# Earlier splitting of the first three dense feed-forward weight halves, overlapped with the mLSTM output projection, and per-chunk interleaving of the normalise and xp split

A Trainium2 kernel in raw Bass, reviewed for correctness before it was run.

## The reference

~~~python
import math
import jax, jax.numpy as jnp
from jax import lax
import numpy as np
D_MODEL = 1024
BATCH = 1
SEQ = 256
DEPTH = 2
DEC_BATCH = 8
DEC_SEQ = 4
PAST_LEN = 1024
PAGE_SIZE = 128
N_A_LAYERS = DEPTH // 2
N_B_LAYERS = DEPTH - N_A_LAYERS
N_DENSE = (DEPTH + 1) // 2
N_MOE = DEPTH // 2
A_HEADS = 8
A_DQK = D_MODEL // (2 * A_HEADS)
A_DV = D_MODEL // A_HEADS
A_CHUNK = 64
GATE_CAP = 15.0
A_PROJ = A_HEADS * (2 * A_DQK + 2 * A_DV + 2)
B_HEADS = 8
Q_LORA = 384
KV_LORA = 256
NOPE_DIM = 128
ROPE_DIM = 64
B_DV = 128
ROPE_THETA = 10000.0
Q_BLOCK = 128
SOFTMAX_SCALE = (NOPE_DIM + ROPE_DIM) ** -0.5
D_FF = 2752
N_EXPERTS = 8
TOP_K = 2
D_FF_EXPERT = 3584
EPS = 1e-6
kernel_name = "yoco_mlstm_mla_moe_step"
def rms_norm(x, g):
    xf = x.astype(jnp.float32)
    y = xf * lax.rsqrt(jnp.mean(xf * xf, axis=-1, keepdims=True) + EPS)
    return (y * g.astype(jnp.float32)).astype(x.dtype)
def rope(x, pos):
    half = ROPE_DIM // 2
    inv = ROPE_THETA ** (-jnp.arange(half, dtype=jnp.float32) / half)
    ang = pos.astype(jnp.float32)[:, None] * inv[None, :]
    shape = (ang.shape[0],) + (1,) * (x.ndim - 3) + (half,)
    cos, sin = jnp.cos(ang).reshape(shape), jnp.sin(ang).reshape(shape)
    x1 = x[..., :half].astype(jnp.float32)
    x2 = x[..., half:].astype(jnp.float32)
    return jnp.concatenate([x1 * cos - x2 * sin, x2 * cos + x1 * sin], axis=-1).astype(x.dtype)
def _mlstm_chunk(carry, inp):
    C, n, m = carry
    q, k, v, li, lf = inp
    L = q.shape[1]
    a = jnp.swapaxes(jnp.cumsum(lf, axis=1), 1, 2)
    li = jnp.swapaxes(li, 1, 2)
    causal = jnp.tril(jnp.ones((L, L), dtype=bool))
    d = jnp.where(causal, a[..., :, None] - a[..., None, :] + li[..., None, :], -jnp.inf)
    inter = a + m[..., None]
    m_t = jnp.maximum(inter, jnp.max(d, axis=-1))
    w = jnp.exp(d - m_t[..., None]) * jnp.einsum('bthk,bshk->bhts', q, k)
    e_inter = jnp.exp(inter - m_t)
    num = jnp.einsum('bhts,bshv->bthv', w, v) + jnp.einsum('bht,bthk,bhkv->bthv', e_inter, q, C)
    den = jnp.sum(w, axis=-1) + e_inter * jnp.einsum('bthk,bhk->bht', q, n)
    h = num / jnp.swapaxes(jnp.maximum(jnp.abs(den), jnp.exp(-m_t)), 1, 2)[..., None]
    m_new = m_t[..., -1]
    e_end = jnp.exp(a[..., -1:] - a + li - m_new[..., None])
    e_carry = jnp.exp(inter[..., -1] - m_new)
    C_new = e_carry[..., None, None] * C + jnp.einsum('bhs,bshk,bshv->bhkv', e_end, k, v)
    n_new = e_carry[..., None] * n + jnp.einsum('bhs,bshk->bhk', e_end, k)
    return (C_new, n_new, m_new), h
def mlstm_recurrence(q, k, v, logi, logf, C0, n0, m0):
    B, T = q.shape[:2]
    L = math.gcd(T, A_CHUNK)
    nc = T // L
    def chunks(x):
        return jnp.moveaxis(x.astype(jnp.float32).reshape((B, nc, L) + x.shape[2:]), 1, 0)
    q = q.astype(jnp.float32) * (A_DQK ** -0.5)
    carry0 = (C0.astype(jnp.float32), n0.astype(jnp.float32), m0.astype(jnp.float32))
    (C, n, m), h = lax.scan(_mlstm_chunk, carry0, (chunks(q), chunks(k), chunks(v), chunks(logi), chunks(logf)))
    h = jnp.moveaxis(h, 0, 1).reshape(B, T, A_HEADS, A_DV)
    return h, C, n, m
def mlstm_layer(x, C0, n0, m0, g_norm, w_in, b_gate, g_head, w_out):
    B, T, _ = x.shape
    xn = rms_norm(x, g_norm)
    proj = xn @ w_in
    hq, hv = A_HEADS * A_DQK, A_HEADS * A_DV
    q, k, v, o, gates = jnp.split(proj, [hq, 2 * hq, 2 * hq + hv, 2 * hq + 2 * hv], axis=-1)
    q = q.reshape(B, T, A_HEADS, A_DQK)
    k = k.reshape(B, T, A_HEADS, A_DQK)
    v = v.reshape(B, T, A_HEADS, A_DV)
    gates = gates.astype(jnp.float32) + b_gate.astype(jnp.float32)
    gates = GATE_CAP * jnp.tanh(gates / GATE_CAP)
    logi = gates[..., :A_HEADS]
    logf = jax.nn.log_sigmoid(gates[..., A_HEADS:])
    h, C, n, m = mlstm_recurrence(q, k, v, logi, logf, C0, n0, m0)
    h = rms_norm(h.astype(x.dtype), g_head).reshape(B, T, hv)
    y = (jax.nn.sigmoid(o) * h) @ w_out
    return y, C, n, m
def shared_latent_kv(h, pos, g_kv, w_dkv, g_ckv):
    hn = rms_norm(h, g_kv)
    ckv, kr = jnp.split(hn @ w_dkv, [KV_LORA], axis=-1)
    return rms_norm(ckv, g_ckv), rope(kr, pos)
def mla_attend(q_lat, q_rope, ckv, krope, q_pos, k_pos):
    B, T = q_lat.shape[:2]
    qb = math.gcd(T, Q_BLOCK)
    nb = T // qb
    def blocks(a):
        return jnp.moveaxis(a.reshape((B, nb, qb) + a.shape[2:]), 1, 0)
    def one_block(args):
        ql, qr, qp = args
        s = (jnp.einsum('bthc,bsc->bhts', ql, ckv) + jnp.einsum('bthr,bsr->bhts', qr, krope)).astype(jnp.float32) * SOFTMAX_SCALE
        s = jnp.where(k_pos[None, :] <= qp[:, None], s, -jnp.inf)
        p = jax.nn.softmax(s, axis=-1).astype(ckv.dtype)
        return jnp.einsum('bhts,bsc->bthc', p, ckv)
    out = lax.map(one_block, (blocks(q_lat), blocks(q_rope), q_pos.reshape(nb, qb)))
    return jnp.moveaxis(out, 0, 1).reshape(B, T, B_HEADS, KV_LORA)
def mla_layer(x, pos, keys_ckv, keys_krope, k_pos, g_norm, w_dq, g_q, w_uq, w_uk, w_uv, w_o):
    B, T, _ = x.shape
    xn = rms_norm(x, g_norm)
    cq = rms_norm(xn @ w_dq, g_q)
    q = (cq @ w_uq).reshape(B, T, B_HEADS, NOPE_DIM + ROPE_DIM)
    q_nope, q_rope = q[..., :NOPE_DIM], rope(q[..., NOPE_DIM:], pos)
    q_lat = jnp.einsum('bthn,chn->bthc', q_nope, w_uk)
    o_lat = mla_attend(q_lat, q_rope, keys_ckv, keys_krope, pos, k_pos)
    o = jnp.einsum('bthc,chv->bthv', o_lat, w_uv).reshape(B, T, B_HEADS * B_DV)
    return o @ w_o
def dense_swiglu(x, g_norm, w_gate, w_up, w_down):
    xn = rms_norm(x, g_norm)
    return (jax.nn.silu(xn @ w_gate) * (xn @ w_up)) @ w_down
def moe_swiglu(x, g_norm, w_router, w_gate, w_up, w_down):
    xn = rms_norm(x, g_norm)
    logits = (xn @ w_router).astype(jnp.float32)
    top_v, top_i = lax.top_k(logits, TOP_K)
    top_w = jax.nn.softmax(top_v, axis=-1)
    gate = jnp.sum(jax.nn.one_hot(top_i, N_EXPERTS, dtype=jnp.float32) * top_w[..., None], axis=-2).astype(x.dtype)
    y = jnp.zeros_like(x)
    for e in range(N_EXPERTS):
        he = jax.nn.silu(xn @ w_gate[e]) * (xn @ w_up[e])
        y = y + gate[..., e:e + 1] * (he @ w_down[e])
    return y
def run_trunk(x, pos, C_in, n_in, m_in, past_ckv, past_krope, p):
    new_C, new_n, new_m = [], [], []
    ckv_new = krope_new = keys_ckv = keys_krope = k_pos = None
    i_dense = i_moe = 0
    for layer in range(DEPTH):
        if layer < N_A_LAYERS:
            a = layer
            y, C, n, m = mlstm_layer(x, C_in[a], n_in[a], m_in[a], p['g_norm_a'][a], p['w_in_a'][a],
                                     p['b_gate_a'][a], p['g_head_a'][a], p['w_out_a'][a])
            new_C.append(C); new_n.append(n); new_m.append(m)
        else:
            if layer == N_A_LAYERS:
                ckv_new, krope_new = shared_latent_kv(x, pos, p['g_kv'], p['w_dkv'], p['g_ckv'])
                if past_ckv is None:
                    keys_ckv, keys_krope, k_pos = ckv_new, krope_new, pos
                else:
                    keys_ckv = jnp.concatenate([past_ckv, ckv_new], axis=1)
                    keys_krope = jnp.concatenate([past_krope, krope_new], axis=1)
                    k_pos = jnp.concatenate([jnp.arange(past_ckv.shape[1], dtype=jnp.int32), pos])
            b = layer - N_A_LAYERS
            y = mla_layer(x, pos, keys_ckv, keys_krope, k_pos, p['g_norm_b'][b], p['w_dq'][b], p['g_q'][b],
                          p['w_uq'][b], p['w_uk'], p['w_uv'], p['w_o_b'][b])
        x = x + y
        if layer % 2 == 0:
            x = x + dense_swiglu(x, p['g_ffn_d'][i_dense], p['w_gate_d'][i_dense], p['w_up_d'][i_dense], p['w_down_d'][i_dense])
            i_dense += 1
        else:
            x = x + moe_swiglu(x, p['g_ffn_m'][i_moe], p['w_router'][i_moe], p['w_gate_m'][i_moe],
                               p['w_up_m'][i_moe], p['w_down_m'][i_moe])
            i_moe += 1
    return rms_norm(x, p['g_final']), jnp.stack(new_C), jnp.stack(new_n), jnp.stack(new_m), ckv_new, krope_new
def setup_inputs(seed: int = 0) -> dict:
    key = jax.random.key(seed)
    ks = iter(jax.random.split(key, 48))
    def nrm(shape, scale):
        return scale * jax.random.normal(next(ks), shape, jnp.float32)
    def gain(shape):
        return 1.0 + nrm(shape, 0.02)
    n_pages = PAST_LEN // PAGE_SIZE
    n_used = DEC_BATCH * n_pages
    n_phys = n_used + n_used // 4
    perm = jax.random.permutation(next(ks), n_phys)
    page_table = perm[:n_used].reshape(DEC_BATCH, n_pages).astype(jnp.int32)
    forget_bias = jnp.broadcast_to(jnp.linspace(3.0, 6.0, A_HEADS, dtype=jnp.float32), (N_A_LAYERS, A_HEADS))
    b_gate_a = jnp.concatenate([nrm((N_A_LAYERS, A_HEADS), 0.1), forget_bias + nrm((N_A_LAYERS, A_HEADS), 0.1)], axis=-1)
    return {
        "x_prompt": nrm((BATCH, SEQ, D_MODEL), 1.0),
        "x_sample": nrm((DEC_BATCH, DEC_SEQ, D_MODEL), 1.0),
        "state_C": nrm((N_A_LAYERS, DEC_BATCH, A_HEADS, A_DQK, A_DV), 0.5),
        "state_n": nrm((N_A_LAYERS, DEC_BATCH, A_HEADS, A_DQK), 0.5),
        "state_m": nrm((N_A_LAYERS, DEC_BATCH, A_HEADS), 1.0),
        "cache_ckv": nrm((n_phys, PAGE_SIZE, KV_LORA), 1.0),
        "cache_krope": nrm((n_phys, PAGE_SIZE, ROPE_DIM), 1.0),
        "page_table": page_table,
        "g_norm_a": gain((N_A_LAYERS, D_MODEL)),
        "w_in_a": nrm((N_A_LAYERS, D_MODEL, A_PROJ), D_MODEL ** -0.5),
        "b_gate_a": b_gate_a,
        "g_head_a": gain((N_A_LAYERS, A_HEADS, A_DV)),
        "w_out_a": nrm((N_A_LAYERS, A_HEADS * A_DV, D_MODEL), (A_HEADS * A_DV) ** -0.5),
        "g_kv": gain((D_MODEL,)),
        "w_dkv": nrm((D_MODEL, KV_LORA + ROPE_DIM), D_MODEL ** -0.5),
        "g_ckv": gain((KV_LORA,)),
        "w_uk": nrm((KV_LORA, B_HEADS, NOPE_DIM), KV_LORA ** -0.5),
        "w_uv": nrm((KV_LORA, B_HEADS, B_DV), KV_LORA ** -0.5),
        "g_norm_b": gain((N_B_LAYERS, D_MODEL)),
        "w_dq": nrm((N_B_LAYERS, D_MODEL, Q_LORA), D_MODEL ** -0.5),
        "g_q": gain((N_B_LAYERS, Q_LORA)),
        "w_uq": nrm((N_B_LAYERS, Q_LORA, B_HEADS * (NOPE_DIM + ROPE_DIM)), Q_LORA ** -0.5),
        "w_o_b": nrm((N_B_LAYERS, B_HEADS * B_DV, D_MODEL), (B_HEADS * B_DV) ** -0.5),
        "g_ffn_d": gain((N_DENSE, D_MODEL)),
        "w_gate_d": nrm((N_DENSE, D_MODEL, D_FF), D_MODEL ** -0.5),
        "w_up_d": nrm((N_DENSE, D_MODEL, D_FF), D_MODEL ** -0.5),
        "w_down_d": nrm((N_DENSE, D_FF, D_MODEL), D_FF ** -0.5),
        "g_ffn_m": gain((N_MOE, D_MODEL)),
        "w_router": nrm((N_MOE, D_MODEL, N_EXPERTS), D_MODEL ** -0.5),
        "w_gate_m": nrm((N_MOE, N_EXPERTS, D_MODEL, D_FF_EXPERT), D_MODEL ** -0.5),
        "w_up_m": nrm((N_MOE, N_EXPERTS, D_MODEL, D_FF_EXPERT), D_MODEL ** -0.5),
        "w_down_m": nrm((N_MOE, N_EXPERTS, D_FF_EXPERT, D_MODEL), D_FF_EXPERT ** -0.5),
        "g_final": gain((D_MODEL,)),
    }
def reference(x_prompt, x_sample, state_C, state_n, state_m, cache_ckv, cache_krope, page_table,
              g_norm_a, w_in_a, b_gate_a, g_head_a, w_out_a,
              g_kv, w_dkv, g_ckv, w_uk, w_uv,
              g_norm_b, w_dq, g_q, w_uq, w_o_b,
              g_ffn_d, w_gate_d, w_up_d, w_down_d,
              g_ffn_m, w_router, w_gate_m, w_up_m, w_down_m,
              g_final):
    p = dict(g_norm_a=g_norm_a, w_in_a=w_in_a, b_gate_a=b_gate_a, g_head_a=g_head_a, w_out_a=w_out_a,
             g_kv=g_kv, w_dkv=w_dkv, g_ckv=g_ckv, w_uk=w_uk, w_uv=w_uv,
             g_norm_b=g_norm_b, w_dq=w_dq, g_q=g_q, w_uq=w_uq, w_o_b=w_o_b,
             g_ffn_d=g_ffn_d, w_gate_d=w_gate_d, w_up_d=w_up_d, w_down_d=w_down_d,
             g_ffn_m=g_ffn_m, w_router=w_router, w_gate_m=w_gate_m, w_up_m=w_up_m, w_down_m=w_down_m,
             g_final=g_final)
    bp, tp = x_prompt.shape[:2]
    pos_p = jnp.arange(tp, dtype=jnp.int32)
    C0 = jnp.zeros((N_A_LAYERS, bp, A_HEADS, A_DQK, A_DV), jnp.float32)
    n0 = jnp.zeros((N_A_LAYERS, bp, A_HEADS, A_DQK), jnp.float32)
    m0 = jnp.zeros((N_A_LAYERS, bp, A_HEADS), jnp.float32)
    y_prompt, C_prompt, n_prompt, m_prompt, ckv_prompt, krope_prompt = run_trunk(
        x_prompt, pos_p, C0, n0, m0, None, None, p)
    bs, ts = x_sample.shape[:2]
    n_pages = page_table.shape[1]
    past_ckv = cache_ckv[page_table].reshape(bs, n_pages * PAGE_SIZE, KV_LORA)
    past_krope = cache_krope[page_table].reshape(bs, n_pages * PAGE_SIZE, ROPE_DIM)
    pos_s = n_pages * PAGE_SIZE + jnp.arange(ts, dtype=jnp.int32)
    y_sample, C_sample, n_sample, m_sample, ckv_sample, krope_sample = run_trunk(
        x_sample, pos_s, state_C, state_n, state_m, past_ckv, past_krope, p)
    return (y_prompt, y_sample, C_prompt, n_prompt, m_prompt, ckv_prompt, krope_prompt,
            C_sample, n_sample, m_sample, ckv_sample, krope_sample)
_drawn_inputs = setup_inputs
def setup_inputs(seed=0):
    import zlib
    import numpy as np
    out = dict(_drawn_inputs(seed))
    spreads = {}
    factors = {'g_head_a': 2.761,
     'g_kv': 2.849,
     'g_ckv': 2.745,
     'g_norm_b': 4.16,
     'g_q': 3.408,
     'g_final': 8.06,
     'g_ffn_m': 2.766}
    for name, (base, spread) in spreads.items():
        noise = np.random.default_rng([zlib.crc32(name.encode()), seed]).standard_normal(out[name].shape)
        drawn = base * np.exp(spread * noise) if base else spread * noise
        out[name] = __import__('jax').numpy.asarray(drawn.astype(out[name].dtype))
    for name, factor in factors.items():
        out[name] = (out[name] * factor).astype(out[name].dtype)
    return out
~~~

## The kernel before

This version passed the check below.

Parts that the change does not touch are left out, as marked.

~~~python
from contextlib import ExitStack
import concourse.bass as bass
from concourse import mybir
F32 = mybir.dt.float32
I32 = mybir.dt.int32
U32 = mybir.dt.uint32
F32R = mybir.dt.float32r
P = 128
D = 1024
DC = D // P
TP = 256
NB, NS = 8, 4
TS = NB * NS
T = TP + TS
TOK = [(0, P, 0), (P, P, 1), (TP, TS, 2)]
H = 8
HP = H // 2
DK, DV = 64, 128
CAP = 15.0
NOPE, ROPE = 128, 64
CKV = 256
CT = CKV // P
QL = 384
QT = QL // P
SCALE = (NOPE + ROPE) ** -0.5
PAGE = 128
NPG = 8
PAST = NPG * PAGE
BUFS = 3
FF = 2752
FT = (FF + P - 1) // P
FLAST = FF - (FT - 1) * P
E = 8
FE = 3584
CW = 512
CE = FE // CW
KD = CW // P
SLOTS = 7
SLOTW = DC * CW
ARENA = 18368
HALFW = SLOTW // 2
HALVES = 7
STAGES = 3
ORDER = [("gate", 0), ("up", 0)] + [(kind, j + (kind != "down")) for j in range(CE - 1) for kind in ("gate", "up", "down")]
ORDER += [("down", CE - 1)]
IH = 2 * len(ORDER)
EPS = 1e-6
NEG = -1e30
EXTRA = 4
ITEMS = E + EXTRA
GAINS = [("g_norm_a", DC), ("g_head_a", H), ("g_ffn_d", DC), ("g_kv", DC), ("g_norm_b", DC), ("g_ffn_m", DC),
# ... lines 52 to 56 left out
CONSTS = [("ident", P), ("ones", P), ("pmask", P), ("smask", (2 * NB - 1) * NS), ("cos", T), ("sin", T),
          ("rot", ROPE), ("bsel", NB), ("eps", 1), ("one", 1)]
MCONSTS = [("tri", P), ("iota", P), ("eidx", 2 * E), ("kbase", 2 * E), ("valid", 3)]
# ... lines 60 to 67 left out
MAT = 8736
WM = TP + P + TS
ACOLS = WM + HP * P
def build(nc, i, out):
    ALU = mybir.AluOpType
    ACT = mybir.ActivationFunctionType
    AX = mybir.AxisListType
    with ExitStack() as ctx:
        ctx.enter_context(nc.allow_non_contiguous_dma(reason="state vectors and gate biases: a few KiB in all"))
        def sb(name, shape, dt=F32):
            return ctx.enter_context(nc.sbuf_tensor(name, shape, dt))
        def sem(name):
            return ctx.enter_context(nc.semaphore(name))
        with nc.sbuf_tensor("ring", [P, SLOTS, SLOTW], F32) as ring:
# ... lines 82 to 94 left out
        with nc.sbuf_tensor("arena", [P, ARENA], F32) as arena:
            pass
        with nc.sbuf_tensor("ffparts", [P, 2 * (FT + DC) * T], F32R) as ffparts:
# ... lines 98 to 103 left out
        bank = [ctx.enter_context(nc.psum_tensor(f"bank{n}", [P, 512], F32)) for n in range(5)]
        wide = ctx.enter_context(nc.psum_tensor("wide", [P, 3 * 512], F32))
# ... lines 106 to 126 left out
        VX = area(0, 3, H, DV + 1)
# ... lines 128 to 164 left out
        PT = area(9792, 384)
# ... lines 166 to 205 left out
        S = {n: sem(n) for n in names}
# ... lines 207 to 226 left out
        FCH = [(n * CW, min(CW, FF - n * CW)) for n in range((FF + CW - 1) // CW)]
# ... lines 228 to 244 left out
        NPRE = len(chunks)
        CH = {name: n for n, (name, _) in enumerate(chunks)}
# ... lines 247 to 253 left out
        FHALF = []
# ... lines 255 to 261 left out
        FGU = len(FHALF)
# ... lines 263 to 280 left out
        SHARED = 6 + 1 + CE + 2
# ... lines 282 to 293 left out
        def _(pe):
# ... lines 295 to 302 left out
            def out_d():
                if n_gd[0] >= 2:
                    pe.wait_ge(S["gd_free"], n_gd[0] - 1)
                n_gd[0] += 1
                return bank[2 + (n_gd[0] - 1) % 2]
# ... lines 308 to 319 left out
            def split_product(o, a, b, start, stop):
                pe.matmul(o, a[0], b[0], start=start, stop=False)
                pe.matmul(o, a[1], b[0], start=False, stop=False)
                return pe.matmul(o, a[0], b[1], start=False, stop=stop)
            def sum_squares(k, chunks_, sq, first):
                if k:
                    pe.wait_ge(S["std_ready"], k)
                for m in range(chunks_):
                    pe.wait_ge(S["sq_ready"], first + m + 1)
                    ins = pe.matmul(bank[7][:, 0:T], ones, sq[:, m, :], start=(m == 0), stop=(m == chunks_ - 1))
                ins.then_inc(S["ss_full"], 1)
            pe.wait_ge(S["ld_const"], 16)
            pe.wait_ge(S["ld_gain"], 16 * len(GAINS))
            pe.transpose(bank[4][:, 0:GROWS], Dh[0][0:GROWS, 0:P], ident[0:GROWS, 0:GROWS]).then_inc(S["gt_full"], 1)
            pe.wait_ge(S["ld_x"], 48)
# ... lines 335 to 345 left out
            for m in range(HP):
                o = out_d()
                for k in range(DC):
                    if m == 0:
                        pe.wait_ge(S["xn_ready"], k + 1)
                    ins = pe.matmul(o[:, 0:T], w[:, k, m * P:(m + 1) * P], xn[:, k, :], start=(k == 0), stop=(k == DC - 1))
                done_d(ins, "k0" if m == HP - 1 else None)
# ... lines 353 to 407 left out
            ins.then_inc(S["inter_full"], 1)
            pe.wait_ge(S["gd_free"], n_gd[0])
            pe.wait_ge(S["e_ready"], 1)
            pe.wait_ge(S["inter_ready"], 1)
            def scores(h):
# ... lines 413 to 420 left out
                pe.matmul(s[:, TP:TP + P], kk[:, P:TP], qq[:, P:TP], start=True, stop=True)
                pe.matmul(s[0:TS, TP + P:WM], kk[:, TP:T], qq[:, TP:T], start=True, stop=True).then_inc(S["s_full"], 1)
            def attend(h):
                if h:
                    pe.wait_ge(S["h_made"], h)
                pe.matmul(bank[4][:, 0:T], ident[0:H, h:h + 1].to_broadcast([H, P]), rA, start=True,
                          stop=True).then_inc(S["m_full"], 1)
                pe.wait_ge(S["W_made"], h + 1)
                for o, v0, v1, v2 in ((bank[5], VX[:, 0, h, 0:DV], VX[:, 1, h, 0:DV], VX[0:TS, 2, h, 0:DV]),
# ... lines 430 to 465 left out
            for h in range(H):
                pe.wait_ge(S["hsq_ready"], h + 1)
                if h >= 2:
                    pe.wait_ge(S["y_ready"], h - 1)
                pe.matmul(bank[4 + h % 2][:, 0:T], ones, Dh[h % 2][:, 0:T], start=True, stop=True).then_inc(S["hss_full"], 1)
            pe.wait_ge(S["st_free"], n_st)
            for m in range(DC):
# ... lines 473 to 482 left out
            for h in range(FGU):
                pe.wait_ge(S["f_lo"], h + 1)
                w = [fview(wpart[:, h % STAGES, part, :], h) for part in range(2)]
                for q in range((FHALF[h][2] + P - 1) // P):
# ... lines 487 to 489 left out
                    for k in range(DC):
                        if f == 0 and h == 0:
                            pe.wait_ge(S["xp_lo"], k + 1)
                        ins = split_product(o[0:rows, 0:T], [p[:, k, q * P:q * P + rows] for p in w],
                                            [xp[:, part, k, :] for part in range(2)], k == 0, k == DC - 1)
# ... lines 495 to 514 left out
            w = wview("dkv", DC, CKV + ROPE)
            pe.wait_ge(S["xn_ready"], 3 * DC)
            for m in range(CT + 1):
                rows = P if m < CT else ROPE
                o = out_d()
                ins = product(o[0:rows, 0:T], [(w[:, k, m * P:m * P + rows], hn[:, k, :]) for k in range(DC)])
                done_d(ins, "dkv" if m == CT else None)
            pe.wait_ge(S["xn_ready"], 4 * DC)
            arrived("dq")
            w = wview("dq", DC, QL)
            pe.wait_ge(S["gd_free"], GD_CQ)
            pe.matmul(bank[4][0:ROPE, 0:T], c("rot", ROPE), rtmp[0], start=True, stop=True).then_inc(S["rot_full"], 1)
            sum_squares(3, CT, ckvT, 3 * DC)
            pe.wait_ge(S["ckv_ready"], 1)
# ... lines 529 to 561 left out
            def latent_q(h):
                pe.wait_ge(S["ga_free"], ga_q + 2 * (h + 1))
                if h:
                    pe.wait_ge(S["qr_ready"], h)
                pe.matmul(bank[4][0:ROPE, 0:T], c("rot", ROPE), rtmp[h % 2], start=True, stop=True).then_inc(S["rot_full"], 1)
                for k in range(CT):
                    o = out_d()
# ... lines 569 to 575 left out
            pe.wait_ge(S["qr_ready"], H)
            pe.wait_ge(S["gd_free"], n_gd[0])
            units = [(h, q) for h in range(H) for q in range(2)]
            def p_scores(u):
# ... lines 580 to 584 left out
                for k in range(CT):
                    pe.matmul(o, qlat[:, k, h, q * P:(q + 1) * P], ckvT[:, k, 0:keys], start=(k == 0), stop=False)
                pe.matmul(o, qrope[:, h, q * P:(q + 1) * P], krT[:, 0:keys], start=False, stop=True).then_inc(S["sc_full"], 1)
            def p_attend(u):
                h, q = units[u]
# ... lines 590 to 607 left out
            NU = len(units)
# ... lines 609 to 680 left out
            for m in range(DC):
# ... lines 682 to 685 left out
                for k in range(DC):
                    if m == 0:
                        pe.wait_ge(S["gd_free"], heads_out - DC + k + 1)
                    ins = pe.matmul(o[:, 0:T], w[:, k, (m % 4) * P:(m % 4 + 1) * P], xn[:, k, :], start=(k == 0), stop=(k == DC - 1))
                done_d(ins, name if m % 4 == 3 else None)
            sum_squares(5, DC, acc_sq, 3 * DC + CT + QT)
            pe.wait_ge(S["xn_ready"], 5 * DC)
            pe.wait_ge(S["ld_wr"], 16)
            for t0, tn, tt in TOK:
                ins = product(bank[4][0:tn, tt * E:(tt + 1) * E], [(xn[:, k, t0:t0 + tn], wg[:, k, 0:E]) for k in range(DC)])
            ins.then_inc(S["lg_full"], 1)
            for src in (xn, xT):
                for t0, tn, tt in TOK:
                    for half in range(2):
# ... lines 700 to 702 left out
                        done_d(ins)
            pe.wait_ge(S["gd_free"], n_gd[0])
            pe.wait_ge(S["mask_ready"], 1)
            pe.wait_ge(S["ld_gf"], 32)
# ... lines 707 to 729 left out
            def combine(it, tile):
                t0, tn, tt = TOK[tile]
                for half in range(2):
                    n = 2 * tile + half
                    free(it, n)
                    split_product(bank[6 + n % 2][0:tn, :], [ptp[:, part, t0:t0 + tn] for part in range(2)],
                                  [yp[:, part, half * CW:(half + 1) * CW] for part in range(2)],
                                  True, True).then_inc(S["misc_full"], 1)
            with pe.Fori(0, n_items) as it:
                def parts(h, a):
# ... lines 740 to 782 left out
                up(0, lambda: combine(it, 1))
                combine(it, 2)
                for j in range(CE - 1):
                    gate(j + 1, gates if j == 0 else None)
                    turn(j)
                    up(j + 1)
                    down(j)
                turn(CE - 1)
                pe.wait_ge(S["p_made"], it + 2)
                free(it, 14)
                gather(0)
                down(CE - 1)
                free(it, 15)
                gather(1)
            pe.wait_ge(S["y_free"], n_items + 1)
            for tile in range(3):
                combine(n_items, tile)
        @block.vector
        def _(v):
            chain = [0]
            def link(ins):
                chain[0] += 1
                ins.then_inc(S["dchain"], 1)
                v.wait_ge(S["dchain"], chain[0])
            def low(dst, src, high):
                return v.tensor_tensor(dst, src, high.bitcast(F32), ALU.subtract)
            n_gd = [0]
            def in_d():
                n_gd[0] += 1
                v.wait_ge(S["gd_full"], n_gd[0])
                return bank[2 + (n_gd[0] - 1) % 2]
            def free_d(ins):
                ins.then_inc(S["gd_free"], 1)
            def normalise(k, chunks_, src, gname, dst, ready, first=True, every=True):
                if first:
                    v.wait_ge(S["std_ready"], k + 1)
                    link(v.reciprocal(stdv(k), stdv(k)))
                for m in range(chunks_):
                    ins = v.scalar_tensor_tensor(out=dst[:, m, :], in0=src[:, m, :], scalar=gain(gname, m),
                                                 in1=stdv(k), op0=ALU.mult, op1=ALU.mult)
                    if every or m == chunks_ - 1:
                        ins.then_inc(S[ready], 1)
            v.wait_ge(S["gt_full"], 1)
            v.tensor_copy(gT[:, :], bank[4][:, 0:GROWS]).then_inc(S["gt_ready"], 1)
            v.wait_ge(S["ld_tiny"], 32)
            v.tensor_scalar(tiny[:, 2:4], tiny[:, 0:2], 1.0 / CAP, None, ALU.mult).then_inc(S["bg_ready"], 1)
            for m in range(DC):
                v.wait_ge(S["x_full"], m + 1)
                v.tensor_copy(xT[:, m, :], bank[m % 2][:, 0:T]).then_inc(S["x_ready"], 1)
            v.wait_ge(S["gt_ready"], 1)
            normalise(0, DC, xT, "g_norm_a", xn, "xn_ready")
            link(v.memset(VX[:, :, :, DV:DV + 1], 1.0))
            link(v.memset(uT[:, :, :], 0.0))
            link(v.memset(rZ[:, :], 0.0))
            for m in range(HP):
                o = in_d()
                free_d(v.tensor_copy(kT[:, m, :], o[:, 0:T]))
            v.wait_ge(S["lf_ready"], 1)
            m0 = tiny[:, 8:16]
            link(v.tensor_scalar(rU, rU, CAP, None, ALU.mult))
            link(v.tensor_scalar(rE, rE, -1.0, None, ALU.mult))
            link(v.tensor_tensor_scan(rA[:, 0:TP], rE[:, 0:TP], rZ[:, 0:TP], 0.0, ALU.add, ALU.add))
            def step(row, t):
                return row[:, TP:T].rearrange("p (b s) -> p b s", s=NS)[:, :, t]
            link(v.tensor_copy(step(rA, 0), step(rE, 0)))
            for t in range(1, NS):
                link(v.tensor_tensor(step(rA, t), step(rA, t - 1), step(rE, t), ALU.add))
            link(v.tensor_tensor(rU, rU, rA, ALU.subtract))
            link(v.tensor_tensor_scan(rM[:, 0:TP], rU[:, 0:TP], rU[:, 0:TP], 0.0, ALU.max, ALU.max))
            link(v.tensor_tensor(step(rM, 0), m0, step(rU, 0), ALU.max))
            for t in range(1, NS):
                link(v.tensor_tensor(step(rM, t), step(rM, t - 1), step(rU, t), ALU.max))
            link(v.tensor_scalar(rE[:, 0:TP], rU[:, 0:TP], rM[:, TP - 1:TP], None, ALU.subtract))
            for t in range(NS):
# ... lines 857 to 927 left out
            n_st = 0
            for g in range(HP):
                n_st += 1
                v.wait_ge(S["st_full"], n_st)
                v.tensor_copy(Cp[:, 2 * g:2 * g + 2, :],
                              bank[(n_st - 1) % 4][0:DK, 0:258].rearrange("p (a b) -> p a b", a=2)).then_inc(S["st_free"], 1)
            def mask_keys(b):
                v.tensor_scalar(kmb[b % 2], Ke[0:TS, 2, :], c("bsel", TS)[:, b:b + 1], None, ALU.mult).then_inc(S["kd_made"], 1)
            v.wait_ge(S["gd_free"], n_gd[0])
            mask_keys(0)
            mask_keys(1)
            for b in range(NB):
                for g in range(2):
                    n_st += 1
                    v.wait_ge(S["st_full"], n_st)
                    o = bank[(n_st - 1) % 4]
                    for jj in range(2):
                        j = 2 * g + jj
                        ins = v.scalar_tensor_tensor(out=Ce[:, j, b, :], in0=Ce[:, j, b, :],
                                                     scalar=eC[:, j * NB + b:j * NB + b + 1],
                                                     in1=o[:, jj * 129:jj * 129 + 129], op0=ALU.mult, op1=ALU.add)
                    ins.then_inc(S["st_free"], 1)
                if b + 2 < NB:
                    mask_keys(b + 2)
            for h in range(H):
                v.wait_ge(S["hstd_ready"], h + 1)
                link(v.reciprocal(den, bank[4 + h % 2][:, 0:T]))
                link(v.scalar_tensor_tensor(out=xn[:, h, :], in0=xn[:, h, :], scalar=gain("g_head_a", h), in1=den,
                                            op0=ALU.mult, op1=ALU.mult))
                v.tensor_tensor(oT[:, h, :], oT[:, h, :], xn[:, h, :], ALU.mult).then_inc(S["y_ready"], 1)
            def add_residual(m):
                o = in_d()
                free_d(v.tensor_tensor(xT[:, m, :], xT[:, m, :], o[:, 0:T], ALU.add))
            for m in range(DC):
                add_residual(m)
            normalise(1, DC, xT, "g_ffn_d", xn, "xn_ready")
            v.wait_ge(S["stored"], 16 * STORES_A)
            for m in range(DC):
                v.wait_ge(S["xp_hi"], m + 1)
                low(xp[:, 1, m, :], xn[:, m, :], xp[:, 0, m, :]).then_inc(S["xp_lo"], 1)
            for h, (name, a0, w) in enumerate(FHALF):
                v.wait_ge(S["f_hi"], h + 1)
                dst, high = (fview(wpart[:, h % STAGES, part, :], h) for part in (1, 0))
                if h < FGU:
                    ins = low(dst, wview(name, DC, FCH[int(name[2:])][1])[:, :, a0:a0 + w], high)
                else:
                    src = wview(name, FT, P)[:, a0:a0 + w, :]
                    if a0:
                        low(dst[:, 0:w - 1, :], src[:, 0:w - 1, :], high[:, 0:w - 1, :])
                        ins = low(dst[0:FLAST, w - 1, :], src[0:FLAST, w - 1, :], high[0:FLAST, w - 1, :])
                    else:
                        ins = low(dst, src, high)
                ins.then_inc(S["f_lo"], 1)
                if h % 2 and 3 <= h < FGU + 2:
                    tiles = [(f, P if f < FT - 1 else FLAST) for f in (h - 3, h - 2)]
                    for f, rows in tiles:
                        o = in_d()
                        v.wait_ge(S["ga_free"], GA_FFN + f + 1)
                        free_d(v.tensor_tensor(sg[f % 3][0:rows, :], sg[f % 3][0:rows, :], o[0:rows, 0:T], ALU.mult))
                    for f, rows in tiles:
                        v.wait_ge(S["hp_hi"], f + 1)
                        low(hp[0:rows, 1, f, :], sg[f % 3][0:rows, :], hp[0:rows, 0, f, :]).then_inc(S["hp_lo"], 1)
                if h % 2 and h >= FGU + 3:
                    add_residual((h - FGU - 3) // 2)
            add_residual(DC - 1)
            normalise(2, DC, xT, "g_kv", hn, "xn_ready")
            normalise(2, DC, xT, "g_norm_b", xn, "xn_ready", first=False)
            for m in range(CT):
                o = in_d()
                free_d(v.tensor_copy(raw[:, m, :], o[:, 0:T]))
            o = in_d()
            free_d(v.tensor_copy(rtmp[0], o[0:ROPE, 0:T]))
            def rotate(n, src):
                v.wait_ge(S["rot_full"], n)
                v.tensor_tensor(rt2, bank[4][0:ROPE, 0:T], c("sin", ROPE), ALU.mult)
                link(v.tensor_tensor(src, src, c("cos", ROPE), ALU.mult))
            rotate(1, rtmp[0])
            v.tensor_tensor(krT, rtmp[0], rt2, ALU.add).then_inc(S["kr_ready"], 1)
            normalise(3, CT, raw, "g_ckv", ckvT, "ckv_ready", every=False)
            for m in range(QT):
                o = in_d()
                if m == 0:
                    v.wait_ge(S["ckv_ready"], 1)
                free_d(v.tensor_copy(raw[:, m, :], o[:, 0:T]))
            for g in range(HP):
                o = in_d()
                free_d(v.tensor_copy(ukT[:, 2 * g:2 * g + 2, :], o[:, :].rearrange("p (a b) -> p a b", a=2)))
            normalise(4, QT, raw, "g_q", cq, "cq_ready", every=False)
            for t0, tn, tt in TOK:
                o = in_d()
# ... lines 1018 to 1058 left out
            NU = len(units)
# ... lines 1060 to 1093 left out
            def split(it, h):
                v.wait_ge(S["hi_ready"], it * IH + h + 1)
                low(wpart[:, stage(h), 1, :], mring[:, place(h % IH), :], wpart[:, stage(h), 0, :]).then_inc(S["lo_ready"], 1)
            for m in range(DC):
                add_residual(m)
# ... lines 1099 to 1164 left out
            def take_tokens(half, count):
                v.wait_ge(S["xg_hi"], count)
                cut = slice(half * CW, (half + 1) * CW)
                low(xgp[:, 1, cut], bank[6 + half][:, :], xgp[:, 0, cut]).then_inc(S[("misc_free", "xg_ready")[half]], 1)
            take_tokens(0, 1)
            take_tokens(1, 2)
            v.memset(cols[0:1, 12:13], 0.0).then_inc(S["gu_done"], 1)
            v.memset(cols[0:1, 15:16], 0.0).then_inc(S["used"], STAGES)
            v.memset(cols[0:1, 13:14], 0.0).then_inc(S["y_free"], 1)
            def accumulate(it, tile):
# ... lines 1175 to 1180 left out
            with v.Fori(0, n_items) as it:
                for h in range(STAGES, IH + STAGES):
                    split(it, h)
                    for j in range(CE):
# ... lines 1185 to 1189 left out
                        if h == min(turn_at(j) + 3, IH - 1):
                            v.wait_ge(S["hh_hi"], it * CE + j + 1)
                            low(hhp[:, j % 2, 1, :], bank[6 + (1 + j) % 2][:, :], hhp[:, j % 2, 0, :]).then_inc(S["misc_free"], 1)
                    if h < STAGES + 3:
                        accumulate(it, h - STAGES)
                    if h == 6:
                        v.wait_ge(S["pg_hi"], it + 1)
                        low(ptp[:, 1, :], bank[6][:, 0:T], ptp[:, 0, :]).then_inc(S["misc_free"], 1)
                        one_hots(bass.ds(it + 1, 1)).then_inc(S["p_made"], 1)
                    if h == IH:
                        take_tokens(0, it * 2 + 3)
                    if h == IH + 1:
                        v.wait_ge(S["y_hi"], it + 1)
                        low(yp[:, 1, 0:CW], bank[4][:, :], yp[:, 0, 0:CW])
                        low(yp[:, 1, CW:D], bank[5][:, :], yp[:, 0, CW:D]).then_inc(S["y_free"], 1)
                        take_tokens(1, it * 2 + 4)
            for tile in range(3):
# ... lines 1207 to 1215 left out
        def _(a):
# ... lines 1217 to 1226 left out
            def in_a():
                n_ga[0] += 1
                a.wait_ge(S["ga_full"], n_ga[0])
                return bank[(n_ga[0] - 1) % 2]
            def high(dst, src):
                return a.activation(dst, src, ACT.Copy)
            def squares(chunks_, src, dst, sem_, first, m0=0):
                for m in range(m0, m0 + chunks_):
                    a.wait_ge(S[sem_], first + m + 1)
                    a.activation(dst[:, m, :], src[:, m, :], ACT.Square).then_inc(S["sq_ready"], 1)
            def root(k, width):
                a.wait_ge(S["ss_full"], k + 1)
                a.activation(stdv(k), bank[7][:, 0:T], ACT.Sqrt, bias=c("eps"), scale=1.0 / width).then_inc(S["std_ready"], 1)
# ... lines 1240 to 1243 left out
            a.wait_ge(S["bg_ready"], 1)
            a.activation(rU, bank[4][0:H, 0:T], ACT.Tanh, bias=tiny[:, 2:3], scale=1.0 / CAP)
            link(a.activation(rE, bank[5][0:H, 0:T], ACT.Tanh, bias=tiny[:, 3:4], scale=1.0 / CAP))
            link(a.activation(rE, rE, ACT.Exp, scale=-CAP))
            a.activation(rE, rE, ACT.Ln, bias=c("one", H), scale=1.0).then_inc(S["lf_ready"], 1)
            for m in range(HP):
                o = in_a()
                a.activation(qT[:, m, :], o[:, 0:T], ACT.Copy, scale=DK ** -0.5).then_inc(S["ga_free"], 1)
            for m in range(DC):
                o = in_a()
                a.activation(oT[:, m, :], o[:, 0:T], ACT.Sigmoid).then_inc(S["ga_free"], 1)
            a.wait_ge(S["uT_full"], 1)
            a.activation(eI.rearrange("p a b -> p (a b)"), bank[5][:, 0:HP * TS], ACT.Exp)
            a.activation(eC, bank[5][:, HP * TS:HP * TS + HP * NB], ACT.Exp)
            a.wait_ge(S["uT_ready"], 2)
            a.activation(uT[:, :, H:2 * H], uT[:, :, H:2 * H], ACT.Exp).then_inc(S["e_ready"], 1)
            for h in range(H):
                a.wait_ge(S["D_made"], h + 1)
                a.activation(Dh[h % 2], Dh[h % 2], ACT.Exp).then_inc(S["exp_done"], 1)
                a.wait_ge(S["m_full"], h + 1)
                a.activation(bank[4][:, 0:T], bank[4][:, 0:T], ACT.Exp).then_inc(S["em_done"], 1)
            a.wait_ge(S["h_made"], H)
            def head_square(h):
                if h >= 2:
                    a.wait_ge(S["hss_full"], h - 1)
                a.activation(Dh[h % 2][:, 0:T], xn[:, h, :], ACT.Square).then_inc(S["hsq_ready"], 1)
            head_square(0)
            for h in range(H):
                if h + 1 < H:
                    head_square(h + 1)
                a.wait_ge(S["hss_full"], h + 1)
                b4 = bank[4 + h % 2][:, 0:T]
                a.activation(b4, b4, ACT.Sqrt, bias=c("eps"), scale=1.0 / DV).then_inc(S["hstd_ready"], 1)
            squares(DC, xT, xn, "gd_free", GD_FFN - DC)
            root(1, D)
            for m in range(DC):
                a.wait_ge(S["xn_ready"], DC + m + 1)
                if m == 0:
                    a.wait_ge(S["stored"], 16 * STORES_A)
                high(xp[:, 0, m, :], xn[:, m, :]).then_inc(S["xp_hi"], 1)
            for h, (name, a0, w) in enumerate(FHALF):
                a.wait_ge(w_full[slot_of[CH[name]]], arrive[CH[name]])
                if h < STAGES:
                    a.wait_ge(*release[CH[("v0", "v1", "out0")[h]]])
                else:
                    a.wait_ge(*f_consumed(h - STAGES))
                dst = fview(wpart[:, h % STAGES, 0, :], h)
                if h < FGU:
                    ins = high(dst, wview(name, DC, FCH[int(name[2:])][1])[:, :, a0:a0 + w])
                else:
                    src = wview(name, FT, P)[:, a0:a0 + w, :]
                    if a0:
                        high(dst[:, 0:w - 1, :], src[:, 0:w - 1, :])
                        ins = high(dst[0:FLAST, w - 1, :], src[0:FLAST, w - 1, :])
                    else:
                        ins = high(dst, src)
                ins.then_inc(S["f_hi"], 1)
                if h % 2 == 0 and 2 <= h < FGU + 1:
                    for f in (h - 2, h - 1):
                        rows = P if f < FT - 1 else FLAST
                        o = in_a()
                        if f >= 3:
                            a.wait_ge(S["hp_lo"], f - 2)
                        a.activation(sg[f % 3][0:rows, :], o[0:rows, 0:T], ACT.Silu).then_inc(S["ga_free"], 1)
                if h % 2 and 3 <= h < FGU + 2:
                    for f in (h - 3, h - 2):
                        rows = P if f < FT - 1 else FLAST
                        a.wait_ge(S["gd_free"], GD_FFN + f + 1)
                        high(hp[0:rows, 0, f, :], sg[f % 3][0:rows, :]).then_inc(S["hp_hi"], 1)
                if h % 2 == 0 and h >= FGU + 4:
                    squares(1, xT, xn, "gd_free", GD_CKV - DC, (h - FGU - 4) // 2)
            squares(2, xT, xn, "gd_free", GD_CKV - DC, DC - 2)
            root(2, D)
            squares(CT, raw, ckvT, "gd_free", GD_CKV)
            root(3, CKV)
            squares(QT, raw, cq, "gd_free", GD_CQ)
            root(4, QL)
            a.wait_ge(S["kr_ready"], 1)
            a.wait_ge(S["cq_ready"], 1)
            for h in range(H):
                if h >= 2:
                    a.wait_ge(S["qr_ready"], h - 1)
                    a.wait_ge(S["gd_full"], GD_QL + CT * (h - 1))
                o = in_a()
                a.activation(qn[h % 2], o[:, 0:T], ACT.Copy).then_inc(S["ga_free"], 1)
                o = in_a()
                a.activation(rtmp[h % 2], o[0:ROPE, 0:T], ACT.Copy).then_inc(S["ga_free"], 1)
            def col(k, n, rows=P):
                return cols[0:rows, 4 * k + n % 2:4 * k + n % 2 + 1]
            units = [(h, q) for h in range(H) for q in range(2)]
            for u, (h, q) in enumerate(units):
                keys = (q + 1) * P
                a.wait_ge(S["max_ready"], u + 1)
# ... lines 1337 to 1348 left out
            for b in range(NB):
                a.wait_ge(S["max_ready"], len(units) + b + 1)
                a.activation(prob[0:TS, :], wide[0:TS, 0:PAST + TS], ACT.Exp, bias=col(1, b, TS), scale=SCALE,
                             accum_out=col(2, b, TS)).then_inc(S["p_exp"], 1)
# ... lines 1353 to 1357 left out
            for h in range(STAGES):
                a.wait_ge(*loaded(0, h))
                high(wpart[:, stage(h), 0, :], mring[:, place(h), :]).then_inc(S["hi_ready"], 1)
            for part in range(2):
                a.activation(yp[:, part, :], ones[:, 0:1].to_broadcast([P, D]), ACT.Copy, scale=0.0)
# ... lines 1363 to 1379 left out
            with a.Fori(0, n_items) as it:
                for h in range(STAGES, IH + STAGES):
# ... lines 1382 to 1391 left out
                    if h == 6:
                        a.wait_ge(S["misc_full"], it * SHARED + 2 + 7)
                        high(ptp[:, 0, :], bank[6][:, 0:T]).then_inc(S["pg_hi"], 1)
                    if h == IH:
                        take_tokens(0, it * SHARED + 2 + SHARED - 1, it * 2 + 3)
                    if h == IH + 1:
                        a.wait_ge(S["used"], it * IH + after("down", CE - 1))
                        high(yp[:, 0, 0:CW], bank[4][:, :])
                        high(yp[:, 0, CW:D], bank[5][:, :]).then_inc(S["y_hi"], 1)
                        take_tokens(1, it * SHARED + 2 + SHARED, it * 2 + 4)
            a.wait_ge(S["acc_done"], 1)
# ... lines 1403 to 1407 left out
        def _(g):
# ... lines 1409 to 1416 left out
            g.wait_ge(S["st_free"], HP)
            g.dma_start(out[2][0, 0].rearrange("h k v -> k h v"), Cp[:, :, 0:DV]).then_inc(S["stored"], 16)
            g.dma_start(out[3][0, 0].rearrange("h k -> k h"), Cp[:, :, DV]).then_inc(S["stored"], 16)
            g.dma_start(out[4][0].rearrange("a h -> h a"), tiny[:, 16:17]).then_inc(S["stored"], 16)
            g.dma_start(out[9][0].rearrange("b h -> h b"), tiny[:, 17:17 + NB]).then_inc(S["stored"], 16)
            g.wait_ge(S["st_free"], HP + 2 * NB)
            for h in range(H):
                r, j = (h % 2) * DK, h // 2
                g.dma_start(out[7][0][:, h].rearrange("b k v -> k b v"), Ce[r:r + DK, j, :, 0:DV]).then_inc(S["stored"], 16)
                g.dma_start(out[8][0][:, h].rearrange("b k -> k b"), Ce[r:r + DK, j, :, DV]).then_inc(S["stored"], 16)
            def load_rotary(b):
                with g.Fori(0, NPG) as j:
                    page = g.value_load(pages[0:1, bass.ds(j + b * NPG, 1)], min_val=0, max_val=i["cache_krope"].shape[0] - 1)
                    g.dma_start(crk[b % BUFS][:, bass.ds(j, 1), :],
                                i["cache_krope"][bass.ds(page, 1), :, :].rearrange("g p c -> p g c")).then_inc(cr_full[b % BUFS], 16)
            g.wait_ge(S["stored"], 16 * STORES_A)
            g.wait_ge(S["gd_full"], GD_FFN + FT)
            g.wait_ge(S["hp_lo"], FT)
            g.wait_ge(S["ld_pages"], 16)
            load_rotary(0)
            load_rotary(1)
            g.wait_ge(S["gd_free"], GD_QL)
            for n, (dst_c, dst_r) in enumerate(((out[5][0], out[6][0]), (out[10], out[11]))):
                for dst, a0, a1 in ((dst_c, 0, CKV), (dst_r, CKV, CKV + ROPE)):
                    if n == 0:
                        g.dma_start(dst.rearrange("(t p) c -> p t c", p=P), ctok[:, 0:2, a0:a1]).then_inc(S["kv_stored"], 16)
                    else:
                        g.dma_start(dst.rearrange("b s c -> (b s) c"), ctok[0:TS, 2, a0:a1]).then_inc(S["kv_stored"], 16)
            for b in range(2, NB):
                if b == 2:
# ... lines 1447 to 1450 left out
            NU = 2 * H
# ... lines 1452 to 1456 left out
        def _(sp):
# ... lines 1458 to 1471 left out
            for n, (name, parts) in enumerate(chunks):
                if name == "dd4":
                    sp.wait_ge(S["gd_full"], GD_FFN + FT)
                    sp.wait_ge(S["hp_lo"], FT)
                    sp.wait_ge(S["stored"], 16 * STORES_A)
                    sp.wait_ge(S["ld_pages"], 16)
                    load_cache(0)
# ... lines 1479 to 1483 left out
                for k, w, at, rows, src in parts:
                    dst = ring[0:rows, slot_of[n], at:at + k * w].rearrange("p (c n) -> p c n", c=k)
                    sp.dma_start(dst, src).then_inc(w_full[slot_of[n]], 16)
            def expert_half(e, h):
                kind, j = ORDER[h // 2]
# ... lines 1489 to 1533 left out
            for t0, tn, tt in TOK:
                sp.wait_ge(S["fin_ready"], tt + 1)
                dst = out[0][0, t0:t0 + tn, :] if tt < 2 else out[1].rearrange("b s d -> (b s) d")
                sp.dma_start(dst, acc[0:tn, tt, :]).then_inc(S["outs"], 16)
            sp.wait_ge(S["outs"], 48)
            sp.wait_ge(S["stored"], 16 * STORES_A)
GA_FFN = HP + DC
GD_FFN = HP + 6 + 3 + DC
GD_CKV = GD_FFN + FT + DC
GD_CQ = GD_CKV + CT + 1
GD_QL = GD_CQ + QT + HP + 3
GD_MOE = GD_QL + CT * H + H + DC
STORES_A = 4 + 2 * H
def shape_constants():
# ... lines 1548 to 1569 left out
    m = {
        "tri": np.where(r[:, None] <= r[None, :], 1.0, 0.0), "iota": np.tile(r, (P, 1)),
        "eidx": np.tile(np.arange(2 * E) // 2, (P, 1)), "kbase": np.tile(P * (1 + np.arange(2 * E) % 2), (P, 1)),
# ... lines 1573 to 1584 left out
_INS = """x_prompt x_sample state_C state_n state_m cache_ckv cache_krope page_table g_norm_a w_in_a b_gate_a g_head_a
    w_out_a g_kv w_dkv g_ckv w_uk w_uv g_norm_b w_dq g_q w_uq w_o_b g_ffn_d w_gate_d w_up_d w_down_d g_ffn_m w_router
    w_gate_m w_up_m w_down_m g_final""".split()
_OUTS = [(1, TP, D), (NB, NS, D), (1, 1, H, DK, DV), (1, 1, H, DK), (1, 1, H), (1, TP, CKV), (1, TP, ROPE),
         (1, NB, H, DK, DV), (1, NB, H, DK), (1, NB, H), (NB, NS, CKV), (NB, NS, ROPE)]
def kernel(**inputs):
# ... lines 1591 to 1596 left out
    for name, value in named.items():
        array = np.ascontiguousarray(value)
        arrays[f"in_{name}"] = array
        handles[name] = nc.dram_tensor(f"in_{name}", array.shape, mybir.dt.from_np(array.dtype), kind="ExternalInput").ap()
    outs = [nc.dram_tensor(f"out_{n}", shape, F32, kind="ExternalOutput").ap() for n, shape in enumerate(_OUTS)]
# ... lines 1602 to 1605 left out
~~~

## The change

The high/low split of the first three feed-forward weight halves is moved ahead of the norm that precedes the dense layer, so that ScalarE and VectorE do it while TensorE still runs the output projection. The split becomes a helper `f_split(h)` on both engines, and the main loop calls it only from `h >= STAGES`. VectorE also alternates `normalise` for one chunk with the `low` split of the chunk before it, using a new `m0` argument. TensorE should then find its first weights and activations ready sooner.

~~~diff
--- before.py
+++ after.py
@@ -812,16 +812,16 @@
                 v.wait_ge(S["gd_full"], n_gd[0])
                 return bank[2 + (n_gd[0] - 1) % 2]
             def free_d(ins):
                 ins.then_inc(S["gd_free"], 1)
-            def normalise(k, chunks_, src, gname, dst, ready, first=True, every=True):
+            def normalise(k, chunks_, src, gname, dst, ready, first=True, every=True, m0=0):
                 if first:
                     v.wait_ge(S["std_ready"], k + 1)
                     link(v.reciprocal(stdv(k), stdv(k)))
-                for m in range(chunks_):
+                for m in range(m0, m0 + chunks_):
                     ins = v.scalar_tensor_tensor(out=dst[:, m, :], in0=src[:, m, :], scalar=gain(gname, m),
                                                  in1=stdv(k), op0=ALU.mult, op1=ALU.mult)
-                    if every or m == chunks_ - 1:
+                    if every or m == m0 + chunks_ - 1:
                         ins.then_inc(S[ready], 1)
             v.wait_ge(S["gt_full"], 1)
             v.tensor_copy(gT[:, :], bank[4][:, 0:GROWS]).then_inc(S["gt_ready"], 1)
             v.wait_ge(S["ld_tiny"], 32)
@@ -957,16 +957,10 @@
                 v.tensor_tensor(oT[:, h, :], oT[:, h, :], xn[:, h, :], ALU.mult).then_inc(S["y_ready"], 1)
             def add_residual(m):
                 o = in_d()
                 free_d(v.tensor_tensor(xT[:, m, :], xT[:, m, :], o[:, 0:T], ALU.add))
-            for m in range(DC):
-                add_residual(m)
-            normalise(1, DC, xT, "g_ffn_d", xn, "xn_ready")
-            v.wait_ge(S["stored"], 16 * STORES_A)
-            for m in range(DC):
-                v.wait_ge(S["xp_hi"], m + 1)
-                low(xp[:, 1, m, :], xn[:, m, :], xp[:, 0, m, :]).then_inc(S["xp_lo"], 1)
-            for h, (name, a0, w) in enumerate(FHALF):
+            def f_split(h):
+                name, a0, w = FHALF[h]
                 v.wait_ge(S["f_hi"], h + 1)
                 dst, high = (fview(wpart[:, h % STAGES, part, :], h) for part in (1, 0))
                 if h < FGU:
                     ins = low(dst, wview(name, DC, FCH[int(name[2:])][1])[:, :, a0:a0 + w], high)
@@ -977,8 +971,23 @@
                         ins = low(dst[0:FLAST, w - 1, :], src[0:FLAST, w - 1, :], high[0:FLAST, w - 1, :])
                     else:
                         ins = low(dst, src, high)
                 ins.then_inc(S["f_lo"], 1)
+            for m in range(DC):
+                add_residual(m)
+                if m in (0, 1, 5):
+                    f_split(min(m, 2))
+            for m in range(DC):
+                normalise(1, 1, xT, "g_ffn_d", xn, "xn_ready", first=(m == 0), m0=m)
+                if m:
+                    v.wait_ge(S["xp_hi"], m)
+                    low(xp[:, 1, m - 1, :], xn[:, m - 1, :], xp[:, 0, m - 1, :]).then_inc(S["xp_lo"], 1)
+            v.wait_ge(S["xp_hi"], DC)
+            low(xp[:, 1, DC - 1, :], xn[:, DC - 1, :], xp[:, 0, DC - 1, :]).then_inc(S["xp_lo"], 1)
+            v.wait_ge(S["stored"], 16 * STORES_A)
+            for h in range(len(FHALF)):
+                if h >= STAGES:
+                    f_split(h)
                 if h % 2 and 3 <= h < FGU + 2:
                     tiles = [(f, P if f < FT - 1 else FLAST) for f in (h - 3, h - 2)]
                     for f, rows in tiles:
                         o = in_d()
@@ -1273,16 +1282,10 @@
                     head_square(h + 1)
                 a.wait_ge(S["hss_full"], h + 1)
                 b4 = bank[4 + h % 2][:, 0:T]
                 a.activation(b4, b4, ACT.Sqrt, bias=c("eps"), scale=1.0 / DV).then_inc(S["hstd_ready"], 1)
-            squares(DC, xT, xn, "gd_free", GD_FFN - DC)
-            root(1, D)
-            for m in range(DC):
-                a.wait_ge(S["xn_ready"], DC + m + 1)
-                if m == 0:
-                    a.wait_ge(S["stored"], 16 * STORES_A)
-                high(xp[:, 0, m, :], xn[:, m, :]).then_inc(S["xp_hi"], 1)
-            for h, (name, a0, w) in enumerate(FHALF):
+            def f_split(h):
+                name, a0, w = FHALF[h]
                 a.wait_ge(w_full[slot_of[CH[name]]], arrive[CH[name]])
                 if h < STAGES:
                     a.wait_ge(*release[CH[("v0", "v1", "out0")[h]]])
                 else:
@@ -1297,8 +1300,22 @@
                         ins = high(dst[0:FLAST, w - 1, :], src[0:FLAST, w - 1, :])
                     else:
                         ins = high(dst, src)
                 ins.then_inc(S["f_hi"], 1)
+            f_split(0)
+            f_split(1)
+            squares(5, xT, xn, "gd_free", GD_FFN - DC)
+            f_split(2)
+            squares(DC - 5, xT, xn, "gd_free", GD_FFN - DC, 5)
+            root(1, D)
+            for m in range(DC):
+                a.wait_ge(S["xn_ready"], DC + m + 1)
+                if m == 0:
+                    a.wait_ge(S["stored"], 16 * STORES_A)
+                high(xp[:, 0, m, :], xn[:, m, :]).then_inc(S["xp_hi"], 1)
+            for h in range(len(FHALF)):
+                if h >= STAGES:
+                    f_split(h)
                 if h % 2 == 0 and 2 <= h < FGU + 1:
                     for f in (h - 2, h - 1):
                         rows = P if f < FT - 1 else FLAST
                         o = in_a()
~~~

## The check

The check is the build for the chip, then a run in the instruction-level simulator with its race detector on. The run must end, and the outputs must be finite and agree with the reference within bounds. The ways it can end:

A. it passes
B. a data race: two accesses to the same memory (SBUF, PSUM or DRAM) that nothing orders, a PSUM bank conflict among them
C. a semaphore race: a wait that different increments can meet, or an increment or clear that is not ordered with a wait and can change what the wait sees
D. deadlock or hang: instructions wait on each other for ever, whether the build finds the cycle, the simulator stops, or the run times out
E. NaN or inf turns up in an output or on the way
F. wrong values: finite, but they differ from the reference by more than the check allows
G. a read of memory that was never written or still holds another tile's data, or an access out of bounds
H. the build refuses the kernel: no space, an operand or instruction that the hardware rules do not allow, or a check of the builder such as low-precision accumulation
I. the chip stops the program with an error

## The review, before the run

**wpart stages reused early (highest risk).** ScalarE now writes stages 0 to 2 of `wpart` before the norm and before its `stored` wait.
- The waits on `release[CH[("v0", "v1", "out0")[h]]]` show that these stages lie over the ring slots of `v0`, `v1` and `out0`. They cannot lie in `ffparts`, because `xp` and `hp` are live there at the same time.
- Stages 0 and 1: `f_split(0)` and `f_split(1)` follow the last `a.wait_ge(S["hss_full"], h + 1)`. TensorE reaches that point only after every v matmul.
- Stage 2: `f_split(2)` follows `squares(5, ...)`, which waits for `gd_free >= GD_FFN - DC + 5`. That is `add_residual(4)`, which follows TensorE's product for m=4. The last use of `out0` is m=3, so the order holds even apart from the release wait.
- VectorE writes part 1 only after `f_hi >= h + 1`, so it inherits ScalarE's waits on the release and on the weight's arrival.

**Deadlock.** This is the place that deserves the least trust, because the slot assignment is not shown.
- VectorE does `add_residual(0)` and then waits for `f_hi >= 1`. ScalarE supplies it once the first gate chunk has arrived.
- If that chunk, or the first up chunk, waited for `out1`'s slot, TensorE would stall on `gd_free` and the cycle would close.
- Seven slots less the three under `wpart` leave four. Their earlier occupants should be the q, k and o weights, all consumed before the output projection. `out1`, gate 0 and up 0 need only three of them, so neither waits for `out1`.
- At m=5 VectorE waits for `f_hi >= 3`. ScalarE needs only the residuals through m=4 and TensorE's m=3, and both are already done. Residuals 6 and 7 then release `squares(DC - 5, ..., 5)`, the root and `std_ready`.

**Semaphore counts.**
- `f_hi` and `f_lo` still rise in order h = 0, 1, 2, 3 and so on, once per half. The three early calls and the `h >= STAGES` guard cover each half exactly once.
- `squares` covers m = 0..4 and then 5..7, so `sq_ready` still gets eight increments with the right `gd_free` thresholds.
- `normalise(1, 1, ..., m0=m)` gives one `xn_ready` per chunk, eight in all. The reciprocal runs only for m=0. Callers with `every=False` keep `m0=0`, so their last-chunk test is unchanged.
- `xp_lo` gets seven increments inside the loop and one after it. TensorE's waits up to `k + 1` = 8 are met.

**Interleaved normalise.** At chunk m, VectorE waits for `xp_hi >= m`. ScalarE's `high` for chunk m-1 needs `xn_ready >= DC + m`, already given by the preceding normalise, so there is no cycle. The same chain orders VectorE's own write of `xn[:, m-1]` before `low` reads it. Concurrent work on `xn` touches different chunks. TensorE's read of the squares in `xn` ended before `std_ready`.

**xp over the arena.** VectorE's `stored` wait now comes after its `low` writes into `xp`. ScalarE waits for `16 * STORES_A` before its first `high`, and VectorE waits for `xp_hi >= 1` before its first `low`. The state stores are therefore ordered before both parts. TensorE's output matmuls are ordered through `ss_full` and `std_ready`, as before.

**Refill of the ring slots.** VectorE's reading `low` follows ScalarE's reading `high` through `f_hi`. An earlier `f_lo` therefore cannot free a chunk that ScalarE is still reading.

**Main loop.** The SiLU work at h=2 and the product work at h=3 stay after their splits. Stage reuse from h=3 still waits on `f_consumed(h - STAGES)`. TensorE can finish h=0 because all `xp_lo` increments precede VectorE's loop.

**PSUM, shapes and numerics.** `in_d` and `in_a` are called in the same order, so bank parity holds. The operands, dtypes and arithmetic of each split are the same. The helpers' `name`, `w`, `dst` and VectorE's `high` are local, and no shown code needs the old loop names.

Chances: A 92%, B 2%, C 1%, D 3%, E 0.3%, F 0.7%, G 0.5%, H 0.4%, I 0.1%.

Forecast: A.

## The result

The version passed the check.

## Which parts matter

Each of these was run through the same check:

- the change without its part at lines 981 to 981 (from `if h % 2 and 3 <= h < FGU + 2:`) of the kernel before: deadlocked ("DeadlockException: Deadlock detected! / simulate(): machine quiescent with 53 timeline(s) still parked — deadlock: /   core 0 I-5064: parked on SemWait { wait: SyncWait { sync_type: semaphore, id: 117, ant_name: Some("std_ready"), wait_mode: sem_ge_imm, wait_value: Some(3), wait_reg: None }, receive_overhead_ns: 7 }")

## Why

**What the left-out part shows.** Without the inserted block, the eight `add_residual` calls, the `normalise(1, ...)` calls and the main loop are gone. The rest of the old loop body falls into VectorE's uncalled `f_split`.
- VectorE then does only `add_residual(DC - 1)` and reaches `normalise(2, ...)`, whose `v.wait_ge(S["std_ready"], k + 1)` asks for 3. That is the value in the tool's message.
- With `GD_FFN - DC` = 13, that one residual brings `gd_free` to 14. By the counts, ScalarE's `squares(5, ...)` then stops at 15, before `root(1, D)`. TensorE's fourth output product also needs 15.
- The fault lies in missing work. The run says nothing about where the early splits are placed.

**Placement of the early splits.** On ScalarE the order is `f_split(0)`, `f_split(1)`, `squares(5, ...)`, `f_split(2)`. `squares(5, ...)` waits for `gd_free` from 14 to 18, which VectorE's residuals 0 to 4 give.
- VectorE calls the splits after residuals 0, 1 and 5, by `if m in (0, 1, 5)` and `f_split(min(m, 2))`. When it stops for `f_hi >= 3`, `gd_free` is already 19, so ScalarE can pass.
- A third call after residual 2 or 3 would close a cycle. VectorE would wait for `f_hi` 3, and ScalarE, before giving it, would wait for a residual that VectorE had not reached. After residual 4 it would still work. Not run.

**Reuse of v0, v1 and out0.** ScalarE keeps `a.wait_ge(*release[CH[("v0", "v1", "out0")[h]]])` before each early write, and the arrival wait on `w_full` before each read. VectorE's `v.wait_ge(S["f_hi"], h + 1)` inherits both. Had the release wait been dropped in the move, stage 2 would still come after the product for m=4. Not run.

**The moved `stored` wait.** VectorE now writes `xp` before its own `v.wait_ge(S["stored"], 16 * STORES_A)`. The order survives because ScalarE waits for `stored` before its first `high` into `xp`, and VectorE waits for `xp_hi` before each `low`. Had ScalarE's wait been moved down too, `xp` could overwrite state still being stored. Not run.

**Interleaved norm.** For chunk m, VectorE gives `xn_ready`, then waits for `xp_hi >= m`, which ScalarE gives from chunk m-1.
- The chain from `xn_ready` through `high` to `xp_hi` also orders VectorE's write of `xn[:, m - 1, :]` before its own read.
- Splitting chunk m-1 leaves one chunk over, and the `low` after the loop covers it. Without it `xp_lo` would stop at 7, while TensorE waits for 8. Not run.

**Counts.** `squares` still gives eight `sq_ready`, in chunks 0 to 4 and 5 to 7. The `m0 + chunks_ - 1` test leaves callers with `m0=0` as they were. On both engines `if h >= STAGES` makes each half split exactly once.

**Not settled.** The slot assignment that lets the first gate and up chunks arrive before the projection ends stands in lines left out. The pass shows that it does not deadlock, but not with what margin. No timing is shown, so whether the change gains anything is open.

## On a chip

The pass gives no evidence of the speed the overlap should bring, and no chip run or timing is shown. The Trainium skill, "VectorE: DVE Perf Modes", says a same-engine read after write without a semaphore can be stale on trn2; in the code the new `normalise`-to-`low` pair is ordered through `xn_ready` and `xp_hi`, so that hazard looks closed, though no chip run confirms it.

## The review in hindsight

The forecast was right. The deciding step was the deadlock trace: "At m=5 VectorE waits for `f_hi >= 3`. ScalarE needs only the residuals through m=4 and TensorE's m=3, and both are already done." It sets the two engines' call orders side by side with real counts.

The second strong step was seeing that the `stored` wait had moved behind the `xp` writes and following `xp_hi` back to ScalarE's own wait.

The argument on chunk arrival was an inference about lines left out. The review marked it as such with "should be" and named it the least trusted place, and the pass agrees with it. No real flaw stands out.

## What to carry to other kernels

When work on two engines is moved ahead of a stage they share, write each engine's calls in order with the semaphore values reached. Check that every wait is met by something that can be reached without needing anything that comes after that wait.

When a wait moves below the writes it used to guard, find the chain through another engine that still guards them, and check that its first link comes before that engine's first write.

A loop split into early calls and a guarded remainder must cover each index once. The block that makes the calls is as necessary as the helper: leaving it out here, together with the residuals, norm and main loop it also holds, deadlocked on `std_ready`.
